# A change to a kernel

A Trainium2 kernel in Tile. Each change is traced through the code before it is run; then its result is given, and at the end why.

## The inputs

From the reference program:

~~~python
D_MODEL = 1024
BATCH = 1
SEQ = 256
DEPTH = 1
N_HEADS = 8
N_KV_HEADS = 2
HEAD_DIM = 64
WINDOW = 128
BLOCK = 128
ATTN_Q = N_HEADS * HEAD_DIM
ATTN_KV = N_KV_HEADS * HEAD_DIM
N_BUCKETS = 32
MAX_EXACT = N_BUCKETS // 2
MAX_DISTANCE = 128
GM_WIDTH = 512
GM_GROUPS = 4
GM_GROUP_DIM = GM_WIDTH // GM_GROUPS
GM_CHUNK = 128
IN_WIDTH = ATTN_Q + 2 * ATTN_KV + 2 * GM_WIDTH + 2 * D_MODEL
N_GROUPS = 4
EXPERTS_PER_GROUP = 8
N_EXPERTS = N_GROUPS * EXPERTS_PER_GROUP
TOP_K = 2
D_EXPERT = 512
MOE_BLOCK = 128
EPS = 1e-6
NEG = -1e30
DEPTH_2 = 2
CHUNK = 64
CONV_CH = 512
CONV_WIDTH = 3
GLA_HEADS = 4
GLA_DK = 64
GLA_DV = 128
GLA_KW = GLA_HEADS * GLA_DK
GLA_VW = GLA_HEADS * GLA_DV
GATE_RANK = 16
GATE_NORMALIZER = 16.0
GATE_LOG_MIN = -1.0
MIX_WIDTH = CONV_CH + GLA_VW
IN_WIDTH_2 = 3 * CONV_CH + 2 * GLA_KW + 2 * GLA_VW + GATE_RANK
D_FF = 2816
N_EXPERTS_2 = 8
D_FF_EXPERT = 2816
N_DENSE = (DEPTH_2 + 1) // 2
N_MOE = DEPTH_2 // 2
LN_EPS = 1e-5
RMS_EPS = 1e-6
def setup_inputs(seed=0):
    out = dict(first_inputs(seed))
    for name, value in second_inputs(seed + 1).items():
        if name != "x":
            out[name + "_2"] = value
    return out
def setup_inputs(seed=0):
    import zlib
    import numpy as np
    out = dict(_drawn_inputs(seed))
    spreads = {}
    factors = {'sinks': 4.456,
     'gm_ln_g': 3.038,
     'gm_ln_b': 2.764,
     'b_router_g': 8.0,
     'b_router_e': 3.885,
     'gk_b_2': 7.548,
     'gla_norm_w_2': 5.591}
    for name, (base, spread) in spreads.items():
        noise = np.random.default_rng([zlib.crc32(name.encode()), seed]).standard_normal(out[name].shape)
        drawn = base * np.exp(spread * noise) if base else spread * noise
        out[name] = jnp.asarray(drawn.astype(out[name].dtype))
    for name, factor in factors.items():
        out[name] = (out[name] * factor).astype(out[name].dtype)
    return out
~~~

## The kernel

This version passes the check below. Parts that the changes do not touch are left out, as marked.

~~~python
from contextlib import ExitStack
import numpy as np
import concourse.bass as bass
import concourse.tile as tile
from concourse import mybir
F32 = mybir.dt.float32
F32R = mybir.dt.float32r
BF16 = mybir.dt.bfloat16
I32 = mybir.dt.int32
U32 = mybir.dt.uint32
PSUM = bass.MemoryType.PSUM
DRAM = bass.MemoryType.DRAM
# ... lines 13 to 15 left out
P = 128
SEQ = 256
D = 1024
KD = D // P
# ... lines 20 to 44 left out
def laid_out(I):
# ... lines 46 to 51 left out
    def rows(a):
        return np.reshape(a, (1, -1))
# ... lines 54 to 63 left out
    put("sink", rows(I["sinks"][0]))
    put("br1", np.concatenate([rows(I["b_router_g"][0]), rows(I["b_router_e"][0])], axis=1))
# ... lines 66 to 82 left out
    gm[:, 0] = rows(I["gm_ln_g"][0])
    gm[:, 1] = rows(I["gm_ln_b"][0])
    gm[:, 2] = I["gm_w_s"][0].transpose(1, 0, 2).reshape(P, 512)
    gm[:, 3] = rows(I["gm_b_s"][0])
# ... lines 87 to 91 left out
class Build:
    def __init__(self, tc, es, ins, out, dbg=None):
        self.tc, self.nc, self.I, self.out, self.dbg = tc, tc.nc, ins, out, dbg
        self.es = es
        self.const = es.enter_context(tc.tile_pool(name="const", bufs=1))
        self.ringp = es.enter_context(tc.tile_pool(name="ring", bufs=1))
        self.ring = self.ringp.tile([P, RING * 4096], F32, name="w")
        self.free = list(range(2 * RING))
        self.extra = []
# ... lines 101 to 107 stand in the diff
        self.order = []
        self.last = {}
# ... lines 110 to 128 stand in the diff
            parts, half = self.tiles[key]
            slots = [[k] if half else [k, k ^ 1] for k in self.free
# ... lines 131 to 137 left out
            for view, src in parts:
                self.nc.sync.dma_start(view(t), src)
# ... lines 140 to 147 stand in the diff
        self.send()
    def ahead(self, i=None, most=RING):
        nc = self.nc
        n = next(k for k, j in enumerate(self.todo) if j >= (self.at if i is None else i))
        while self.nxt < len(self.todo) and self.nxt < n + min(most, AHEAD + 1):
# ... lines 153 to 155 left out
            _, key, part = self.jobs[k]
            if key not in self.live and k != i:
                break
            src = part(self.there(key))
# ... lines 160 to 169 left out
            nc.scalar.activation(shaped(hi), src, AF.Copy)
# ... lines 171 to 174 left out
            if self.last[key] == k:
                self.used(key)
    def run(self):
# ... lines 178 to 186 stand in the diff
            elif key is not None:
                run(self.there(key))
                if self.last[key] == self.at:
                    self.used(key)
                self.catch_up()
# ... lines 192 to 200 stand in the diff
            x[0] -= 1
    def settled(self, need):
        if any(need(i, c) for i, c in self.pending):
            self.catch_up(True)
    def finish(self):
        while self.chain:
            self.chain.pop(0)()
    def ps(self, tag="mm", name=None):
        return self.psum.tile([P, 512], F32, name=name or tag, tag=tag)
    def new_phase(self, name, cut=True):
        if self.phase is not None:
            self.phase.close()
        self.phase = ExitStack()
        if cut:
            pool = self.phase.enter_context(self.tc.tile_pool(name=name + "_w", bufs=1))
            self.cut = pool.tile([P, AHEAD + 1, 2, 1024], F32R, name="wh")
        self.pp = self.phase.enter_context(self.tc.tile_pool(name=name, bufs=1))
    def t(self, shape, name, dt=F32, bufs=None, tag=None):
        kw = {} if bufs is None else {"bufs": bufs}
        return self.pp.tile(shape, dt, name=name, tag=tag or name, **kw)
    def sm(self, shape, name, dt=F32):
        return self.small.tile(shape, dt, name=name, tag=name)
    def dump(self, name, ap):
        if self.dbg is not None:
# ... lines 225 to 229 left out
    def mm(self, out, lhsT, rhs, start, stop):
        self.nc.tensor.matmul(out, lhsT=lhsT, rhs=rhs, start=start, stop=stop)
# ... lines 232 to 236 left out
    def split(self, hi, lo, x):
        nc = self.nc
        nc.scalar.activation(hi, x, AF.Copy)
# ... lines 240 to 270 left out
        self.spare = "acc"
# ... lines 272 to 297 left out
    def transposed(self, hi, lo, A, B, tmp=None):
        nc = self.nc
        todo = []
        for g in range(KD // 2):
# ... lines 302 to 304 left out
            for a in range(2):
                j = jj + a
                src, dst = ps[:, a * 256:(a + 1) * 256], d[:, a, :]
                if g % 2 == 0:
                    nc.vector.tensor_scalar(out=dst, in0=src, scalar1=A[:, j:j + 1], scalar2=B[:, j:j + 1],
                                            op0=OP.mult, op1=OP.add)
                else:
                    nc.scalar.activation(dst, src, AF.Identity, scale=A[:, j:j + 1], bias=B[:, j:j + 1])
            if hi is not None:
                todo.append(lambda jj=jj, d=d: self.split(hi[:, jj:jj + 2, :], lo[:, jj:jj + 2, :], d))
                if len(todo) > 1:
                    todo.pop(0)()
        for f in todo:
            f()
        self.spare = "mm"
# ... lines 320 to 323 left out
    def setup(self):
        nc, I = self.nc, self.I
# ... lines 326 to 338 left out
        self.grow = [self.const.tile([P, D], F32, name=f"grow{i}") for i in range(2)]
        self.cs = self.const.tile([P, 16], F32, name="cs")
        self.gkw = self.const.tile([16, 2, 256], F32, name="gkw")
        self.ones = self.const.tile([P, P], F32, name="ones")
        nc.gpsimd.memset(self.ones, 1.0)
# ... lines 344 to 346 left out
        nc.scalar.activation(self.cs, self.tab("c"), AF.Silu)
        nc.vector.tensor_sub(self.upper, self.tab("tril"), self.ident)
    def ada_bias(self, i):
        ap = self.I["b_ada"][0:1, :] if i == 0 else self.I["ada_b_2"][i - 1:i, :]
        for k in range(2):
# ... lines 352 to 392 stand in the diff
                    self.pending.discard((i, c))
                s = self.sm([P, P], "ada_s")
                if c in (4, 5, 10, 11):
                    nc.vector.scalar_tensor_tensor(out=s, in0=ps[:, 0:P], scalar=1.0 if i > 0 else 0.0,
                                                   in1=self.bias_a[:, i % 2, c // 6 * 2 + c % 2, :],
                                                   op0=OP.add, op1=OP.add)
                    if i > 0:
                        nc.vector.tensor_scalar_mul(s, s, 1.0 / ALPHA)
                    dst = self.grow[0 if c < 10 else 1]
                    for g in range(4):
                        o = (c % 2) * 512 + g * P
                        nc.gpsimd.partition_broadcast(dst[:, o:o + P], s[32 * g:32 * g + 1, :])
                else:
                    nc.vector.tensor_copy(s, ps[:, 0:P])
                    self.later.append([1 if self.spare == "mm" else 4, lambda: cols(c, s)])
            def cols(c, s):
                self.pending.discard((i, c))
                ps = self.ps(self.spare)
                self.transpose(ps[:, 0:P], s)
                k = slice(c * 4, c * 4 + 4)
# ... lines 413 to 419 stand in the diff
        sh, sc = self.mod[i][:, o:o + 8], self.mod[i][:, o + 8:o + 16]
        self.settled(lambda k, c: k == i and c // 6 == which - 1 and c % 6 < 4)
        A = self.sm([P, 8], "ss_a")
        nc.vector.tensor_mul(A, sc, g)
        if b is None:
# ... lines 425 to 436 left out
    def rel_bias_step(self, k):
# ... lines 438 to 440 left out
        for half in range(2):
            n, lt = self.rel_n[k % 2][:, half], self.rel_l[k % 2][:, half]
            q = self.pos[:, SEQ:].rearrange("p (b i q) -> p b i q", b=2, i=4)[:, blk, 2 * half:2 * half + 2, q0:q0 + nq]
            nc.gpsimd.tensor_tensor(out=n.rearrange("p i (q s) -> p i q s", q=nq),
                                    in0=q.unsqueeze(3).to_broadcast([P, 2, nq, ns]),
                                    in1=self.npk[:, 0:ns].unsqueeze(1).unsqueeze(1).to_broadcast([P, 2, nq, ns]),
                                    op=OP.add)
            nc.scalar.activation(lt, n, AF.Sign, bias=th[:, 0:1])
            nc.vector.scalar_tensor_tensor(out=lt, in0=n, scalar=th[:, 1:2], in1=lt, op0=OP.is_lt, op1=OP.is_equal)
    def rel_bias_rows(self, k):
        blk, nq, ns, q0 = (1, 2, 256, 2 * k) if k < 4 else (0, 4, 128, 4 * (k - 4))
        ps = self.ps()
# ... lines 453 to 455 left out
        self.nc.scalar.activation(dst, ps.rearrange("p (q s) -> p q s", q=nq), AF.Copy)
# ... lines 457 to 472 left out
    def first_block(self):
        nc, I, J = self.nc, self.I, self.job
# ... lines 475 to 484 left out
        def wjob(c, m, evac):
            def split(t):
                return view(t, c)[:, :, m * P:(m + 1) * P]
            def run(wh, wl):
                ps = self.ps()
                self.mm3([(ps[:, 0:SEQ], (wh[:, j, :], wl[:, j, :]), (self.hh[:, j, :], self.hl[:, j, :]),
                           j == 0, j == KD - 1) for j in range(KD)], 1)
                evac(ps[:, 0:SEQ])
            J(run, ("win", c), split)
        def qjob(i):
            def split(t):
                return view(t, 0).rearrange("p j (two h d) -> p j two h d", two=2, d=64)[:, :, :, i, :]
            def run(wh, wl):
                ps = self.ps()
                self.mm3([(ps[:, 0:SEQ], (wh[:, j, :], wl[:, j, :]), (self.hh[:, j, :], self.hl[:, j, :]),
                           j == 0, j == KD - 1) for j in range(KD)], 1)
                nc.scalar.activation(self.qT[:, i, :], ps[:, 0:SEQ], AF.Copy)
            J(run, ("win", 0), split)
        def gvjob(c, n0, dst0):
            box = {}
            for half in range(2):
                def split(t, half=half):
                    return view(t, c)[:, 4 * half:4 * half + 4, n0:n0 + 256]
                def run(wh, wl, half=half):
                    if half == 0:
                        box["ps"] = [self.ps(), self.ps()]
                    self.mm3([(box["ps"][t][:, 0:256], [h[:, half * 4 + jj, t * P:(t + 1) * P] for h in (self.hh, self.hl)],
                               (wh[:, jj, :], wl[:, jj, :]), half == jj == 0, half * 4 + jj == KD - 1)
                              for jj in range(4) for t in range(2)], 0)
                    if half == 1:
                        for t in range(2):
                            nc.scalar.activation(self.gv[:, t, dst0:dst0 + 256], box["ps"][t][:, 0:256],
                                                 AF.Gelu_apprx_tanh)
# ... lines 518 to 522 left out
        def xn(t):
# ... lines 524 to 526 left out
        step, rows = self.rel_bias_step, self.rel_bias_rows
# ... lines 528 to 602 left out
        def softmax(blk):
# ... lines 604 to 614 left out
            def last():
                nc.scalar.activation(e, e, AF.Exp)
                nc.vector.tensor_add(d, d, e)
                nc.vector.reciprocal(d, d)
                nc.gpsimd.tensor_tensor(out=s, in0=s, in1=d.unsqueeze(2).to_broadcast([P, 8, n]), op=OP.mult)
# ... lines 620 to 643 left out
        def gm_w():
# ... lines 645 to 647 left out
            tril = self.tab("tril").unsqueeze(1).to_broadcast([P, 4, P])
# ... lines 649 to 666 left out
        def ya_split():
            ya = self.t([P, 3, 4, SEQ], "yas", F32R, tag="s")
            self.yah, self.yal, self.ybl = ya[:, 0], ya[:, 1], ya[:, 2]
            self.split(self.yah, self.yal, self.ya)
        def yb_split():
            self.ybh = self.t([P, 4, SEQ], "ybh", F32R, tag="xn1")
            self.split(self.ybh, self.ybl, self.gu)
        def steps():
            self.chain += [lambda: gm_ln(0), lambda: gm_ln(1), gm_w, lambda: scores1(0), lambda: scores1(1), turn_v]
            self.chain += [lambda: scores0(0), lambda: scores0(1), lambda: gm_mix(0), lambda: gm_mix(1)]
            self.chain += softmax(1) + softmax(0) + [ya_begin] + attend(1) + attend(0) + [ya_split, yb_split]
# ... lines 678 to 681 left out
        def sig(dst, m):
            return lambda ps: nc.scalar.activation(dst()[:, m, :], ps, AF.Copy)
        def sigmoid(g, a, b):
            nc.scalar.activation(g[:, a:b, :], g[:, a:b, :], AF.Sigmoid)
        sga, sgb = lambda: self.sga, lambda: self.sgb
# ... lines 687 to 693 stand in the diff
        gvjob(3, 0, 256)
        J(steps)
# ... lines 696 to 702 stand in the diff
        for m in range(2):
# ... lines 704 to 710 stand in the diff
        self.ada_jobs(0, [10])
        for m in range(2):
            wjob(7, m, sig(sgb, 6 + m))
        self.ada_jobs(0, [11])
# ... lines 715 to 722 left out
        def merge_job(key, q):
            def split(t):
                return t.rearrange("p (i n) -> p i n", i=4)[:, :, q * 256:(q + 1) * 256]
            def run(wh, wl):
                yh, yl = (self.yah, self.yal) if key == "pa" else (self.ybh, self.ybl)
                ps = self.ps()
                self.mm3([(ps[:, a * 256:(a + 1) * 256], [w[:, i, a * P:(a + 1) * P] for w in (wh, wl)],
                           (yh[:, i, :], yl[:, i, :]), a == i == 0, a == 1 and i == 3)
                          for a in range(2) for i in range(4)], 1)
                sl = slice(2 * q, 2 * q + 2)
                ps = ps.rearrange("p (a b) -> p a b", a=2)
                if key == "pa":
                    nc.vector.tensor_mul(self.sga[:, sl, :], self.sga[:, sl, :], ps)
                else:
                    nc.vector.tensor_mul(self.sgb[:, sl, :], self.sgb[:, sl, :], ps)
                    nc.gpsimd.tensor_add(self.sga[:, sl, :], self.sga[:, sl, :], self.sgb[:, sl, :])
                    self.later.append([1, lambda: self.split(self.mh[:, sl, :], self.ml[:, sl, :], self.sga[:, sl, :])])
            J(run, key, split)
        for q in range(4):
            merge_job("pa", q)
            if q % 2 == 0:
                self.ada_jobs(1, [q // 2])
# ... lines 745 to 749 left out
        for q in range(4):
            merge_job("pb", q)
            if q == 0:
                self.ada_jobs(1, [2])
        def out_jobs(key, w, lhs, kt, order):
            for n, c in enumerate(order):
# ... lines 756 to 758 left out
                for i in range(4):
                    def split(t, i=i):
                        return t.rearrange("p (i n) -> p i n", i=4)[:, i:i + 1, :]
                    def run(wh, wl, kk=c * 4 + i, first=n == i == 0, last=n * 4 + i == kt - 1):
                        if first:
                            self.acc = [self.ps("acc") for _ in range(4)]
                        xh, xl = lhs(kk)
                        self.mm3([(self.acc[t * 2 + h], [x[:, t * P:(t + 1) * P] for x in (xh, xl)],
                                   [w[:, 0, h * 512:(h + 1) * 512] for w in (wh, wl)], first, last)
                                  for t in range(2) for h in range(2)], 0)
# ... lines 769 to 773 left out
    def logits(self, hT, name, n, w):
        nc = self.nc
        c0, g = COL[name].start, P // w
        ps, pt = self.ps(), self.ps()
# ... lines 778 to 780 left out
        sums, L = self.sm([P, 512], "sv"), self.t([P, 2, n], "lg")
# ... lines 782 to 809 left out
        ps = self.ps()
# ... lines 811 to 856 left out
        ps = self.ps()
# ... lines 858 to 875 left out
        ps = self.ps()
# ... lines 877 to 879 left out
    def first_moe(self):
        nc, I, J = self.nc, self.I, self.job
        box = {}
        def rows():
            xn = self.t([P, 2, D], "mxn", tag="mxt", bufs=2)
            box["lp"] = self.t([P, 2, 8], "lp")
            nc.gpsimd.memset(box["lp"], -BIG)
            return [xn[:, t, :] for t in range(2)]
        def route():
            xn, lp = self.xn, box["lp"]
# ... lines 890 to 931 left out
        self.slots = slots
# ... lines 933 to 936 left out
        def gather(b):
            Pm = box["Pm"]
            XT = self.t([P, KD, 4, C1], "mxt", bufs=2)
            for jj in range(0, KD, 2):
# ... lines 941 to 947 left out
                for a in range(2):
                    j = jj + a
                    nc.vector.tensor_scalar(out=XT[:, j].rearrange("p e s -> p (e s)"), in0=ps[:, a * 256:(a + 1) * 256],
                                            scalar1=self.mA[:, j:j + 1], scalar2=self.mB[:, j:j + 1],
                                            op0=OP.mult, op1=OP.add)
            self.batch = getattr(self, "batch", {})
            self.batch[b] = (Pm, XT)
        def combine(e):
            PT, Yh, Yl = self.pend.pop(e)
            for t in range(2):
                for Y in (Yh, Yl):
                    for dh in range(2):
                        r = slice(64 * dh, 64 * dh + 64)
                        self.mm(self.acc[t * 2 + dh], PT[r, t * P:(t + 1) * P], Y[r, :],
                                e == 0 and Y is Yh, e == NE1 - 1 and Y is Yl)
        def many():
            def body(e, rk, w):
                XY = self.t([P, 2, D], "ov_x", tag="mxt", bufs=2)
                X, Y = XY[:, 0, :].rearrange("p (j s) -> p j s", j=KD), XY[:, 1, :]
                for base in (C1, C1 + P):
                    Pt = [self.t([P, P], f"ov_p{t}", tag="mH", bufs=2) for t in range(2)]
                    PT = self.t([P, 256], "ov_pt", tag="mPT", bufs=2)
# ... lines 970 to 972 left out
                    for nm in ("w_gate", "w_up"):
                        ps = self.ps()
                        for j in range(KD):
                            wt = self.t([P, FE1], "ov_wt", tag="mYl", bufs=2)
# ... lines 977 to 979 left out
                        gu.append(ps)
                    s, HT = (self.t([P, 512], f"ov_{x}", tag="mYh", bufs=2) for x in ("s", "ht"))
                    self.ov_hidden(gu[0], gu[1], 512, s, HT)
                    for h in range(2):
                        sl = slice(h * 512, (h + 1) * 512)
                        ps = self.ps()
                        for i in range(4):
                            wt = self.t([P, 512], "ov_wt", tag="mYl", bufs=2)
# ... lines 988 to 991 left out
                    for t in range(2):
                        for h in range(2):
                            sl = slice(h * 512, (h + 1) * 512)
                            ps = self.ps()
                            self.mm(ps, PT[:, t * P:(t + 1) * P], Y[:, sl], True, True)
                            y = self.t([P, 512], "ov_s", tag="mYh", bufs=2)
# ... lines 998 to 1004 stand in the diff
        J(lambda: setattr(self, "pend", {}))
        J(lambda: gather(0))
        J(lambda: self.weights())
        J(many)
        J(lambda: setattr(self, "acc", [self.ps("acc") for _ in range(4)]))
        for e in range(NE1):
# ... lines 1011 to 1019 left out
            def proj(t, e=e, a=0, half=0, box=box):
# ... lines 1021 to 1024 left out
                w3 = t.rearrange("p (j n) -> p j n", j=4)
                for jj in range(4):
                    j = half * 4 + jj
                    for fh in range(2):
                        self.mm(ps[64 * fh:64 * fh + 64, a * 256:(a + 1) * 256], XT[:, j, e % 4, :],
                                w3[:, jj, fh * 256:(fh + 1) * 256], j == 0, j == KD - 1)
                if half == 0:
                    return
                if a == 0:
                    box["s"] = self.t([P, 256], "msg", bufs=2)
                    nc.scalar.activation(box["s"], ps[:, 0:256], AF.Silu)
                else:
                    H = self.t([P, 256], "mH", bufs=2)
                    nc.vector.tensor_mul(H, box["s"], ps[:, 256:512])
                    box["H"] = H
            def middle(e=e, box=box):
# ... lines 1041 to 1048 left out
                PT = self.t([P, 256], "mPT", F32R, bufs=2)
                nc.scalar.activation(PT, ps[:, 0:256], AF.Copy)
# ... lines 1051 to 1058 left out
                HT = self.t([P, 2, 2, C1], "mHT", bufs=2)
                nc.vector.tensor_copy(HT.rearrange("p a b c -> p (a b c)"), ps[:, 0:256])
                box["HT"] = HT
            def down(t, e=e, half=0, box=box):
                w3 = t.rearrange("p (i n) -> p i n", i=2)
# ... lines 1064 to 1066 left out
                for ii in range(2):
                    i = half * 2 + ii
                    for dh in range(2):
                        self.mm(ps[64 * dh:64 * dh + 64, :], box["HT"][:, i % 2, i // 2, :],
                                w3[:, ii, dh * 512:(dh + 1) * 512], i == 0, i == 3)
                if half == 0:
                    return
                Yh = self.t([P, 512], "mYh", F32R, bufs=2)
                Yl = self.t([P, 512], "mYl", F32R, bufs=2)
                nc.scalar.activation(Yh, ps, AF.Copy, scale=box["ws"])
# ... lines 1077 to 1083 left out
            if e % 4 == 2 and e < NE1 - 4:
                J(lambda b=e // 4 + 1: places(b))
                J(lambda b=e // 4 + 1: gather(b))
# ... lines 1087 to 1093 stand in the diff
            self.xn = xn() if xn else [self.t([P, D], f"xn{t}") for t in range(2)]
# ... lines 1095 to 1101 stand in the diff
        A, B = self.scale_shift(l + 1, which, self.tab(g[0]), None if b is None else self.tab(b[0]))
        self.ahead()
        self.transposed(hi, lo, A, B, tmp)
        self.gain(self.xn, g[1], None if b is None else b[1])
    def gain(self, xn, g, b):
# ... lines 1107 to 1109 left out
        if b is not None:
            rb = self.t([P, D], "row_b")
            self.bcast_row(rb, b)
        for t in range(2):
            nc.gpsimd.tensor_mul(self.x[t], xn[t], rg)
            if b is not None:
                nc.gpsimd.tensor_add(self.x[t], self.x[t], rb)
    def mixer(self, l):
        nc, I, J = self.nc, self.I, self.job
        w = I["w_in_2"][l]
        def begin():
# ... lines 1121 to 1126 left out
                g, b = ("final_g", I["final_g"].unsqueeze(0)), None
            else:
# ... lines 1129 to 1135 stand in the diff
        for c in range(6):
            self.weight(("win2", l, c), [(lambda t: t.rearrange("p (j n) -> p j n", j=KD),
                                          w[:, c * 512:(c + 1) * 512].rearrange("(j p) n -> p j n", p=P))])
        def wjob(c, m, n, evac):
            def split(t):
# ... lines 1141 to 1143 left out
            def run(wh, wl):
                ps = self.ps()
                o = ps[0:n, 0:SEQ]
                self.mm3([(o, (wh[:, j, :], wl[:, j, :]), (self.uh[:, j, :], self.ul[:, j, :]), j == 0, j == KD - 1)
                          for j in range(KD)], 1)
                evac(o)
            J(run, ("win2", l, c), split)
        def vjobs():
            box = {}
            for q in range(4):
                def split(t, q=q):
                    return t.rearrange("p (j n) -> p j n", j=KD)[:, 2 * q:2 * q + 2, :]
                def run(wh, wl, q=q):
                    if q == 0:
                        box["ps"] = [self.ps(), self.ps()]
                    self.mm3([(box["ps"][t], [u[:, 2 * q + jj, t * P:(t + 1) * P] for u in (self.uh, self.ul)],
                               (wh[:, jj, :], wl[:, jj, :]), q == jj == 0, 2 * q + jj == KD - 1)
                              for jj in range(2) for t in range(2)], 0)
                    if q == 3:
                        self.v2 = self.t([P, 2, 512], "v2", tag="xn0")
                        for t in range(2):
                            nc.scalar.activation(self.v2[:, t, :], box["ps"][t], AF.Copy)
                J(run, ("win2", l, 4), split)
        def glow(o):
            self.gl = self.t([16, SEQ], "gl")
            nc.vector.tensor_copy(self.gl, o)
            self.chain += gate()
# ... lines 1171 to 1190 left out
        def decayed():
# ... lines 1192 to 1203 left out
            def last():
                nc.scalar.activation(self.t1, self.t1, AF.Exp)
                nc.gpsimd.tensor_mul(self.t1, self.t1, self.k2)
                self.dec = self.t([P, 8], "dec")
                nc.scalar.activation(self.dec.unsqueeze(2), bl, AF.Exp)
# ... lines 1209 to 1212 left out
                ps = box["ps"] = [self.ps(), self.ps()]
# ... lines 1214 to 1281 left out
        def gated():
# ... lines 1283 to 1287 left out
            def split():
                yh, yl = self.t([P, 4, SEQ], "ygh", F32R, tag="xn0"), self.t([P, 4, SEQ], "ygl", F32R, tag="row_b")
                self.split(yh, yl, self.y[:, 4:8, :])
                self.yc = [self.t([P, 4, SEQ], "ych", F32R, tag="o"), self.t([P, 4, SEQ], "ycl", F32R, tag="xn1")]
                self.yg = [yh, yl]
            return [lambda: y(0), lambda: y(1), split]
        def conv(m):
            def f(o):
# ... lines 1296 to 1299 left out
                for k in (1, 2):
                    c = (2 - k) * 4 + m
                    nc.vector.scalar_tensor_tensor(out=y[:, k:], in0=z[:, :SEQ - k], scalar=w[:, c:c + 1], in1=y[:, k:],
                                                   op0=OP.mult, op1=OP.add)
            return f
        def conv_out(m):
            def f(o):
                nc.vector.tensor_mul(self.y[:, m, :], self.y[:, m, :], o)
                self.chain.append(lambda: self.split(self.yc[0][:, m, :], self.yc[1][:, m, :], self.y[:, m, :]))
            return f
        def ev(name, m, f=AF.Copy):
# ... lines 1311 to 1320 left out
        def steps(f):
            def g():
                self.chain += f()
# ... lines 1324 to 1326 left out
        for m in range(2):
            wjob(3, m, P, ev("q2", m))
# ... lines 1329 to 1344 stand in the diff
        steps(gated)
        for m in range(4):
# ... lines 1347 to 1349 left out
    def ffn(self):
        nc, I, J = self.nc, self.I, self.job
        wg, wu, wd = I["ffn_w_gate_2"][0], I["ffn_w_up_2"][0], I["ffn_w_down_2"][0]
        def begin():
            self.uh = self.t([P, KD, SEQ], "uh", F32R)
            self.ul = self.t([P, KD, SEQ], "ul", F32R)
# ... lines 1356 to 1362 stand in the diff
            n = min(512, FF2 - c * 512)
            nm = n // P
# ... lines 1365 to 1370 left out
            for m in range(nm):
                for a, key in enumerate(("fg", "fu")):
                    def split(t, n=n, m=m):
                        return t[:, :KD * n].rearrange("p (j n) -> p j n", j=KD)[:, :, m * P:(m + 1) * P]
                    def run(wh, wl, m=m, a=a, box=box, nm=nm):
                        if a == 0:
                            if m == 0:
                                box["Hl"] = self.t([P, 4, SEQ], "fHl", F32R, bufs=2)
                                box["Hh"] = self.t([P, 4, SEQ], "fHh", F32R, bufs=2)
                        ps = self.ps()
                        self.mm3([(ps[:, 0:256], (wh[:, j, :], wl[:, j, :]), (self.uh[:, j, :], self.ul[:, j, :]),
                                   j == 0, j == KD - 1) for j in range(KD)], 1)
                        if a == 0:
                            box["s"] = self.t([P, SEQ], "fs", bufs=2)
                            nc.scalar.activation(box["s"], ps[:, 0:256], AF.Silu)
                        else:
                            H = self.t([P, SEQ], "fH", bufs=2)
# ... lines 1388 to 1394 stand in the diff
                def run(wh, wl, m=m, c=c, box=box):
                    k = c * 4 + m
                    if k == 0:
                        self.acc = [self.ps("acc") for _ in range(4)]
                    H, Hh = box["Hl"], box["Hh"]
                    self.mm3([(self.acc[t * 2 + h], [x[:, m, t * P:(t + 1) * P] for x in (Hh, H)],
                               [w[:, 0, h * 512:(h + 1) * 512] for w in (wh, wl)], k == 0, k == NF - 1)
                              for t in range(2) for h in range(2)], 0)
                J(run, ("fd", c), split)
    def second_moe(self):
        nc, I, J = self.nc, self.I, self.job
        wg, wu, wd = I["moe_w_gate_2"][0], I["moe_w_up_2"][0], I["moe_w_down_2"][0]
        NC = 6
        def rows():
            xn = self.t([P, 2, D], "nxn", tag="nxtl")
            return [xn[:, t, :] for t in range(2)]
        def begin():
# ... lines 1412 to 1415 left out
            nc.scalar.activation(self.nxh[0], self.xn[0], AF.Copy)
            self.transposed(None, hT, self.mA, self.mB)
            nc.vector.tensor_sub(self.nxl[0], self.xn[0], self.nxh[0].bitcast(F32))
            nc.scalar.activation(self.nxh[1], self.xn[1], AF.Copy)
            nc.gpsimd.tensor_sub(self.nxl[1], self.xn[1], self.nxh[1].bitcast(F32))
            L = self.logits(hT, "wr2", NE2, 32)
            v, f = self.top2(L, "t2")
            self.dispatch(v, f, NE2)
            for t in range(2):
                nc.scalar.activation(self.x[t], self.xn[t], AF.Copy)
# ... lines 1426 to 1428 left out
        def places(b):
            Pm = [self.t([P, 2, C2], f"np{t}", F32R, bufs=2) for t in range(2)]
# ... lines 1431 to 1474 left out
        def proj_jobs(e, c, box):
            n = min(512, FF2 - c * 512)
            nj = 1024 // n
            for a, key in enumerate(("g2", "u2")):
                for q in range(KD // nj):
                    def split(t, n=n, q=q, nj=nj):
                        q = q % (1024 // n)
                        return t.rearrange("p (j n) -> p j n", n=n)[:, q * nj:(q + 1) * nj, :]
                    def run(wh, wl, a=a, q=q, nj=nj, n=n):
                        _, Xh, Xl = self.batch[e // 2]
                        s0 = slice((e % 2) * C2, (e % 2) * C2 + C2)
                        if q == 0:
                            box[a] = self.ps()
                        self.mm3([(box[a][:, 0:n], [x[:, q * nj + jj, s0] for x in (Xh, Xl)],
                                   (wh[:, jj, :], wl[:, jj, :]), q == jj == 0, q * nj + jj == KD - 1)
                                  for jj in range(nj)], 0)
                        if q == KD // nj - 1:
                            if a == 0:
                                box["s"] = self.t([P, 512], "ns")
                                nc.scalar.activation(box["s"][:, 0:n], box[0][:, 0:n], AF.Silu)
                            else:
                                box["H"] = self.t([P, 512], "nH", bufs=2)
                                nc.vector.tensor_mul(box["H"][:, 0:n], box["s"][:, 0:n], box[1][:, 0:n])
                    J(run, (key, e, c, q * n // 1024), split)
        def turn(e, c, box):
            n = min(512, FF2 - c * 512)
            def run():
                ps = self.ps()
                for i in range(n // P):
                    self.transpose(ps[:, i * P:(i + 1) * P], box["H"][:, i * P:(i + 1) * P])
                hi = self.t([P, 512], "nTh", F32R)
                lo = self.t([P, 512], "nTl", F32R)
                nc.scalar.activation(hi[:, 0:n], ps[:, 0:n], AF.Copy)
                nc.vector.tensor_sub(lo[:, 0:n], ps[:, 0:n], hi[:, 0:n].bitcast(F32))
                box["T"] = (hi, lo)
            J(run)
        def down_jobs(e, c, box, eb):
            n = min(512, FF2 - c * 512)
            nm = n // P
            for m in range(nm):
                def split(t, m=m):
                    return t.rearrange("p (i n) -> p i n", i=2)[:, m % 2:m % 2 + 1, :]
                def run(wh, wl, m=m):
                    k = c * 4 + m
                    if k == 0:
                        eb["Y"] = [self.ps("acc"), self.ps("acc")]
                    hi, lo = box["T"]
                    self.mm3([(eb["Y"][h], [x[:, m * P:(m + 1) * P] for x in (hi, lo)],
                               [w[:, 0, h * 512:(h + 1) * 512] for w in (wh, wl)], k == 0, k == FF2 // P - 1)
                              for h in range(2)], 0)
                J(run, ("d2", e, c, m // 2), split)
        def weights_of_slots(e, eb):
            def run():
                Pm = self.batch[e // 2][0]
                ps = self.ps()
                for t in range(2):
                    self.mm(ps[:, 256:256 + NE2], Pm[t][:, e % 2, :].bitcast(F32), self.W[:, t, :], t == 0, t == 1)
                for t in range(2):
                    self.transpose(ps[:, t * P:(t + 1) * P], Pm[t][:, e % 2, :].bitcast(F32))
                PT = self.t([P, 256], "nPT", F32R, bufs=2)
                nc.scalar.activation(PT, ps[:, 0:256], AF.Copy)
                ws = self.sm([P, 1], "mws")
                nc.vector.tensor_copy(ws, ps[:, 256 + e:257 + e])
                eb["PT"], eb["ws"] = PT, ws
# ... lines 1539 to 1550 left out
        def combine(e, eb):
            def run():
                Yh, Yl = eb["Yh"]
                for t in range(2):
                    for h in range(2):
                        sl = slice(h * 512, (h + 1) * 512)
                        ps = self.ps()
                        self.mm(ps, eb["PT"][:, t * P:(t + 1) * P], Yh[:, sl], True, False)
                        self.mm(ps, eb["PT"][:, t * P:(t + 1) * P], Yl[:, sl], False, True)
                        dst = self.x[t][:, sl]
                        nc.vector.tensor_add(dst, dst, ps)
            J(run)
        def many():
            def body(e, rk, w):
                Pt = self.t([P, 2, P], "ov_p", tag="nPT", bufs=2)
                X = self.t([P, KD, P], "ov_x", tag="row_g")
                PT = self.t([P, 256], "ov_pt", tag="nPT", bufs=2)
                ws = self.t([P, 1], "ov_ws")
                self.ov_gather(rk, w, C2, [Pt[:, t, :] for t in range(2)], self.nxh, self.nxl, X, PT, ws)
                acc = [self.ps("acc"), self.ps("acc")]
                s = self.t([P, 512], "ov_s", tag="nH", bufs=2)
# ... lines 1572 to 1575 left out
                for c in range(NC):
# ... lines 1577 to 1584 left out
                    for h in range(2):
                        for i in range(n // P):
                            k = c * 4 + i
                            product(acc[h], HT[:, i * P:(i + 1) * P],
# ... lines 1589 to 1591 left out
                for h in range(2):
                    sl = slice(h * 512, (h + 1) * 512)
                    nc.vector.scalar_tensor_tensor(out=Y[:, sl], in0=acc[h], scalar=ws, in1=self.grow[1][:, sl],
                                                   op0=OP.mult, op1=OP.mult)
                for t in range(2):
                    for h in range(2):
                        sl = slice(h * 512, (h + 1) * 512)
                        ps = self.ps()
# ... lines 1600 to 1606 stand in the diff
        J(first)
        prev = None
        waiting = None
        for e in range(NE2):
            eb = {}
            for c in range(NC):
                n = min(512, FF2 - c * 512)
                for half in range(n // 256):
                    rows = slice(half * 512, half * 512 + (512 if n == 512 else D))
                    for key, w in (("g2", wg), ("u2", wu)):
                        self.weight((key, e, c, half), [(lambda t, n=n: t.rearrange("p (j n) -> p j n", n=n),
                                                         w[e][rows, c * 512:c * 512 + n].rearrange("(j p) n -> p j n", p=P))],
# ... lines 1619 to 1622 left out
            for c in range(NC):
                box = {}
                proj_jobs(e, c, box)
                if e == c == 0:
                    J(lambda: self.settled(lambda _, c: c > 9))
# ... lines 1628 to 1631 left out
                if prev is not None:
# ... lines 1633 to 1639 left out
                if c == 1 and waiting is not None:
                    combine(*waiting)
                    waiting = None
                if more and c == NC - 3:
                    J(lambda b=e // 2 + 1: self.chain.extend([lambda: places(b), lambda: None] + gather(b)))
                prev = (e, c, box, eb)
        down_jobs(*prev)
        def end(eb=prev[3]):
# ... lines 1648 to 1651 left out
            y = [self.sm([P, 512], "sv") for _ in range(2)]
# ... lines 1653 to 1718 left out
~~~

## The check

Each version is built for the chip and then run in the instruction-level simulator with its race detector on. The run must end, and the outputs must be finite and agree with the reference within bounds. A version can fail by a data race, a semaphore race, a deadlock, NaN or inf, wrong values, a read of memory that it has not written, or a refusal by the build. The simulator fills memory that was never written with NaN and refuses most reads of bytes that still belong to an earlier tile. Tile gives a tile its slot at its first write; tiles of one tag take their slots in the order in which the code first writes them, while other ready work may be reordered; a deadlock over slots is found when the kernel is built.

## Change 1, to the kernel above

~~~diff
--- before.py
+++ after.py
@@ -101,7 +101,6 @@
         self.psum = es.enter_context(tc.tile_pool(name="psum", bufs=4, space=PSUM))
         self.dram = es.enter_context(tc.tile_pool(name="scratch", bufs=1, space=DRAM))
         self.small = es.enter_context(tc.tile_pool(name="small", bufs=2))
-        self.accp = es.enter_context(tc.tile_pool(name="accp", bufs=1))
         self.phase = None
         self.jobs = []
         self.tiles = {}
@@ -110,19 +109,18 @@
         self.live = {}
         self.sent = 0
         self.later = []
-        self.slow = []
         self.chain = []
         self.spare = "mm"
         self.walls = []
         self.pending = set()
     def weight(self, key, parts, half=False):
         self.tiles[key] = parts, half
-    def job(self, run, key=None, split=None, slow=False):
+    def job(self, run, key=None, split=None):
         if key is not None:
             if key not in self.last:
                 self.order.append(key)
             self.last[key] = len(self.jobs)
-        self.jobs.append((run, key, "slow" if slow else split))
+        self.jobs.append((run, key, split))
     def send(self):
         while self.sent < len(self.order):
             key = self.order[self.sent]
@@ -140,8 +138,6 @@
             self.live[key] = t, slots[0]
             self.sent += 1
     def there(self, key):
-        while key not in self.live:
-            self.slow.pop(0)()
         return self.live[key][0]
     def used(self, key):
         self.free += self.live.pop(key)[1]
@@ -178,9 +174,7 @@
         self.todo = [i for i, j in enumerate(self.jobs) if callable(j[2])]
         self.parts, self.nxt = {}, 0
         for self.at, (run, key, split) in enumerate(self.jobs):
-            if split == "slow":
-                run(self.there(key), lambda key=key: self.used(key))
-            elif split is not None:
+            if split is not None:
                 self.ahead(self.at)
                 run(*self.parts.pop(self.at))
                 self.catch_up()
@@ -192,9 +186,8 @@
             else:
                 run()
     def catch_up(self, all=False):
-        for tasks, n in ((self.chain, 0 if all else 2), (self.slow, len(self.slow) if all else 3)):
-            for _ in range(min(n, len(tasks))):
-                tasks.pop(0)()
+        for _ in range(0 if all else min(2, len(self.chain))):
+            self.chain.pop(0)()
         while all and self.later or self.later and self.later[0][0] <= 0:
             self.later.pop(0)[1]()
         for x in self.later:
@@ -352,41 +345,24 @@
             o = (4 + 6 * k) * 512
             self.nc.gpsimd.dma_start(self.bias_a[0:P:32, i % 2, 2 * k:2 * k + 2, :],
                                      ap[:, o:o + 1024].rearrange("o (c g n) -> (o g) c n", g=4, n=P))
-    def ada_jobs(self, i, chunks, vector=False):
+    def ada_jobs(self, i, chunks):
         nc = self.nc
         w = self.I["w_ada"][0] if i == 0 else self.I["ada_w_2"][i - 1]
         for c in chunks:
             key = ("ada", i, c)
             self.weight(key, [(lambda t: t.rearrange("p (j n) -> p j n", j=KD),
                                w[:, c * 512:(c + 1) * 512].rearrange("(j p) n -> p j n", p=P))])
-            def run(t, done=None, c=c):
+            def run(t, c=c):
                 self.pending.add((i, c))
                 if c == 0 and i > 0:
                     self.ada_bias(i)
                 w3 = t.rearrange("p (j n) -> p j n", j=KD)
                 o = 0 if i == 0 else 8
-                if vector:
-                    def mul(j):
-                        nc.scalar.activation(w3[:, j, :], w3[:, j, :], AF.Copy, scale=self.cs[:, o + j:o + j + 1])
-                    def add(n):
-                        nc.gpsimd.tensor_add(w3[:, 0:n, :], w3[:, 0:n, :], w3[:, n:2 * n, :])
-                    def last():
-                        acc = self.accp.tile([P, 512], F32, name="ada_acc", tag="ada_acc")
-                        nc.gpsimd.tensor_add(acc, w3[:, 0, :], w3[:, 1, :])
-                        done()
-                        self.later.append([4, lambda: sums(c, acc)])
-                    self.slow += [lambda j=j: mul(j) for j in range(KD)] + [lambda: add(4), lambda: add(2), last]
-                else:
-                    ps = self.ps(self.spare)
-                    for j in range(KD):
-                        for g in range(4):
-                            self.mm(ps[32 * g:32 * g + 32, 0:P], self.cs[:, o + j:o + j + 1].to_broadcast([P, 32]), w3[:, j, g * P:(g + 1) * P],
-                                    j == 0, j == KD - 1)
-                    rows(c, ps)
-            def sums(c, acc):
                 ps = self.ps(self.spare)
-                for g in range(4):
-                    self.mm(ps[32 * g:32 * g + 32, 0:P], self.ones[:, 0:32], acc[:, g * P:(g + 1) * P], True, True)
+                for j in range(KD):
+                    for g in range(4):
+                        self.mm(ps[32 * g:32 * g + 32, 0:P], self.cs[:, o + j:o + j + 1].to_broadcast([P, 32]), w3[:, j, g * P:(g + 1) * P],
+                                j == 0, j == KD - 1)
                 rows(c, ps)
             def rows(c, ps):
                 if c in (4, 5, 10, 11):
@@ -413,7 +389,7 @@
                 nc.vector.scalar_tensor_tensor(out=self.mod[i][:, k], in0=ps[:, 0:P:32],
                                                scalar=1.0 if c in (2, 3, 8, 9) else 0.0,
                                                in1=self.tab(f"ada_b{i}")[:, k], op0=OP.add, op1=OP.add)
-            self.job(run, key, slow=vector)
+            self.job(run, key)
     def scale_shift(self, i, which, g, b=None):
         nc = self.nc
         o = 0 if which == 1 else 24
@@ -687,7 +663,7 @@
         wjob(1, 2, gelu_evac(0))
         wjob(1, 3, gelu_evac(1))
         wjob(2, 0, gelu_evac(2))
-        self.ada_jobs(0, [4], True)
+        self.ada_jobs(0, [4])
         wjob(2, 1, gelu_evac(3))
         gvjob(2, 256, 0)
         J(self.rel_bias_load)
@@ -696,7 +672,7 @@
         self.ada_jobs(0, [5])
         wjob(3, 2, sig(sga, 0))
         wjob(3, 3, sig(sga, 1))
-        self.ada_jobs(0, [6], True)
+        self.ada_jobs(0, [6])
         for m in range(4):
             wjob(4, m, sig(sga, 2 + m))
         self.ada_jobs(0, [7])
@@ -704,7 +680,7 @@
             wjob(5, m, sig(sga, 6 + m))
         for m in range(2):
             wjob(5, 2 + m, sig(sgb, m))
-        self.ada_jobs(0, [8], True)
+        self.ada_jobs(0, [8])
         for m in range(4):
             wjob(6, m, sig(sgb, 2 + m))
         self.ada_jobs(0, [9])
@@ -998,7 +974,7 @@
                             nc.vector.tensor_mul(y, ps, self.grow[1][:, sl])
                             nc.vector.tensor_add(self.x[t][:, sl], self.x[t][:, sl], y)
             self.overflow(NE1, C1, body)
-        self.enter("moe1", 0, True, rows, 1, [3, 4])
+        self.enter("moe1", 0, True, rows, [(1, [3, 4])])
         J(route)
         J(lambda: places(0))
         J(lambda: self.counts())
@@ -1087,7 +1063,7 @@
             for half in range(2):
                 J(lambda t, f=down, half=half: f(t, half=half), ("d", e, half))
         J(lambda: combine(NE1 - 1))
-    def enter(self, name, grow, rms, xn, i, chunks):
+    def enter(self, name, grow, rms, xn, chunks):
         def begin():
             self.settled(lambda _, c: c // 2 == (2 + 3 * grow))
             self.new_phase(name, name != "moe1")
@@ -1095,7 +1071,8 @@
             self.add_normed(self.acc, self.grow[grow], self.xn, RMS_EPS if rms else LN_EPS / ALPHA ** 2, rms)
         self.walls.append(len(self.jobs))
         self.job(begin)
-        self.ada_jobs(i, chunks)
+        for i, c in chunks:
+            self.ada_jobs(i, c)
         for t in range(2):
             self.job(lambda t=t: self.turn(t))
     def modulated(self, l, which, g, b, hi, lo, tmp=None):
@@ -1129,7 +1106,7 @@
                 g, b = ("ln2_g0", I["ln2_g_2"][0:1, :]), ("ln2_b0", I["ln2_b_2"][0:1, :])
             tmp = self.t([P, KD, SEQ], "u_tmp", tag="y")
             self.modulated(l, 1, g, b, self.uh, self.ul, lambda g: tmp[:, 2 * g:2 * g + 2, :])
-        self.enter(f"mix{l}", 1, l == 0, None, l + 1, [6, 7])
+        self.enter(f"mix{l}", 1, l == 0, None, ([(1, [6, 7, 8])], [(2, [4, 5, 6, 7])])[l])
         J(begin)
         self.weight(("win2", l, 6), [(lambda t: t[:, 0:KD * 16].rearrange("p (j n) -> p j n", j=KD),
                                       w[:, 3072:3088].rearrange("(j p) n -> p j n", p=P))])
@@ -1329,16 +1306,14 @@
         for m in range(2):
             wjob(3, 2 + m, P, ev("k2", m))
         steps(decayed)
-        self.ada_jobs(l + 1, ([5], [8])[l], True)
+        self.ada_jobs(l + 1, ([5], [8])[l])
         vjobs()
         steps(recurrence)
-        self.ada_jobs(l + 1, ([8], [9])[l], True)
+        self.ada_jobs(l + 1, [9])
         for m in range(4):
             wjob(1, m, P, ev("z", m))
         for m in range(4):
             wjob(2, m, P, conv(m))
-        if l == 0:
-            self.ada_jobs(1, [9], True)
         J(alloc_sg)
         for m in range(4):
             wjob(5, m, P, ev("sg", m, AF.Silu))
@@ -1356,7 +1331,7 @@
             tmp = [self.t([P, 4, SEQ], "u_tmp", tag="fHl", bufs=2) for _ in range(2)]
             self.modulated(0, 2, ("ln1_g0", I["ln1_g_2"][0:1, :]), ("ln1_b0", I["ln1_b_2"][0:1, :]),
                            self.uh, self.ul, lambda g: tmp[g // 2][:, g % 2 * 2:g % 2 * 2 + 2, :])
-        self.enter("ffn", 0, False, None, 1, [10, 11])
+        self.enter("ffn", 0, False, None, [(1, [10, 11]), (2, [0, 1])])
         J(begin)
         NF = FF2 // P
         for c in range(6):
@@ -1388,7 +1363,7 @@
                             nc.vector.tensor_mul(H, box["s"], ps[:, 0:256])
                             self.split(box["Hh"][:, m, :], box["Hl"][:, m, :], H)
                     J(run, (key, c), split)
-            self.ada_jobs(2, ([0, 1], [2], [3], [4], [5], [])[c], True)
+            self.ada_jobs(2, ([2], [3], [], [], [], [])[c])
             for m in range(nm):
                 def split(t, m=m, nm=nm):
                     return t[:, :nm * D].rearrange("p (i n) -> p i n", i=nm)[:, m:m + 1, :]
@@ -1600,7 +1575,7 @@
                         self.mm(ps, PT[:, t * P:(t + 1) * P], Y[:, sl], True, True)
                         nc.vector.tensor_add(self.x[t][:, sl], self.x[t][:, sl], ps)
             self.overflow(NE2, C2, body)
-        self.enter("moe2", 0, False, rows, 2, [10, 11])
+        self.enter("moe2", 0, False, rows, [(2, [10, 11])])
         J(begin)
         J(lambda: places(0))
         J(lambda: self.counts())
~~~

### Trace

1. Hunks in order.
 - `accp` pool (one `[P,512]` tag), `self.slow` and the `slow=` argument of `job` go away.
 - `there` loses its loop that popped slow tasks.
 - `run` loses the `"slow"` branch.
 - `catch_up` drains only `chain`, then `later`.
 - `ada_jobs` keeps only the matmul form; `sums` and its use of `self.ones` go.
 - Chunks 4, 6, 8 of layer 0 become plain jobs.
 - `enter` takes a list of `(i, chunks)`; four callers change.
 - Mixer chunks move: `[6,7,8]` or `[4,5,6,7]` at entry, then `[5]` or `[8]`, then `[9]`.
 - ffn entry gains `(2,[0,1])`; its loop keeps `[2]` and `[3]` only.
 Touched: PSUM tags `mm` and `acc`, small tag `ada_s` (2 slots), `mod`, `grow`, `bias_a`, ring slots.

2. Is every chunk still produced exactly once? Layer 0: 4 to 11 stand in the printed lines and 0 to 3 lie in lines left out, which the diff does not alter. Layer 1: 0 and 1 (`[q // 2]` at q=0 and q=2), 2, then `[3,4]` at moe1, `[6,7,8]` at mix0, `[5]`, `[9]`, and `[10,11]` at ffn. That is twelve. Layer 2: `[0,1]` at ffn, 2, 3, `[4,5,6,7]` at mix1, `[8]`, `[9]`, `[10,11]` at moe2. Twelve again, none double.

3. Does each consumer come after its producer?
 - mix0 calls `scale_shift(1,1)`, chunks 0..3, the last at moe1 entry.
 - ffn calls `scale_shift(1,2)`, chunks 6..9, all inside mix0.
 - mix1 calls `scale_shift(2,1)`, chunks 0..3, all inside ffn.
 - moe2's modulation needs layer 2's 6..9, all inside mix1.
 `settled` flushes `later` when a needed chunk is still in `pending`. With `all=True` the new `range(0 if all ...)` pops no chain task, as before, and the `while all and self.later` loop empties `later`. Nothing the old slow list held can be missing.

4. `grow` is single. Chunks 4 and 5 write `grow[0]`, 10 and 11 write `grow[1]`. Could an early write destroy a value still wanted? `grow[0]` is read in `begin` of moe1, ffn and moe2, through `self.add_normed(self.acc, self.grow[grow], ...)`. Layer 1's 4 runs after moe1's `begin`, its 5 in mix0, before ffn's. Layer 2's 4 and 5 now run after mix1's `begin`, which reads `grow[1]`, and before moe2's. For `grow[1]`, 10 and 11 of layer 1 still follow mix0's `begin`, and moe1's overflow body reads layer 0's value before that. All orders survive, and Tile orders the accesses themselves.

5. `bias_a[:, i % 2]`: `ada_bias(2)` fires at `c == 0 and i > 0`, now at ffn entry, into index 0. Layer 0's readers of index 0 (4, 5, 10, 11) finished by moe1. Layer 1's 10 and 11 at ffn use index 1. Layer 2's 4 reads index 0 in mix1, after the load. For layer 0's chunk 4, which reads the bias a few jobs sooner, the load stands in lines left out.

6. `there` now returns `self.live[key][0]` at once. Could a key be absent? `order` follows first use, and `send` issues in that order. The old path kept a tile until `done()`, several jobs later; now `if self.last[key] == self.at: self.used(key)` frees it in the same job and `used` belongs to the code that calls `send`. Around ada 4 the only partly used earlier key is `("win", 2)`; in ffn, all `fg`/`fu` jobs of the block precede the ada job. So slots are freed sooner than before. The slot test itself is in lines 131 to 137, left out.

7. The call `run(self.there(key))` matches `def run(t, c=c)`. The old third argument `True` is gone from every printed caller, and `enter` has five arguments after self, matching all four printed calls. The tuple-unpacked `for i, c in chunks` passes a list as `chunks`; `run` binds its own `c=c`, and `i` is the parameter of that `ada_jobs` call.

8. Matmul form: `ps[32 * g:32 * g + 32, 0:P]`, stationary `cs` broadcast to 32 columns, moving 128 columns, j from 0 to 7. Four groups are open in one bank at once. Does one group's start at j=0 clear another's bits? The Trainium skill's PSUM page gives the zero region as bank by written quadrants, and calls groups in different quadrants independent. g=0..3 are four separate quadrants, so each accumulates its eight products. Operands are float32 in SBUF and the output is PSUM, legal for TensorE. The result is the same dot product that the multiply-and-add tree gave.

9. `ada_s` has two slots. In `rows`, a chunk outside (4,5,10,11) keeps `s` until `cols`, queued with 4 when `spare` is `"acc"`. Mix0 entry now runs three such chunks. By hand: 6 queued at 4, `catch_up` makes it 3; 7 queued, giving 2 and 3; 8 calls `self.sm` with both slots still awaiting `cols`. Then 1, 2, 3. The `turn` jobs have no key, so no `catch_up`. The first `wjob` brings 6 to 0, the second runs `cols(6)`. So s8's first write precedes in the code the transpose that frees s6. Is this a cycle?

10. s8's writer is `nc.vector.tensor_copy(s, ps[:, 0:P])`, and it waits for the transpose in `cols(6)`. That transpose needs s6 (written), the identity, and a PSUM tile of the then current `spare`. `transposed` ends with `self.spare = "mm"`, so the tag is `mm`. Earlier `mm` tiles include those of the first two mixer jobs; these depend on `uh`/`ul`, hence on modulation from chunks 0..3, not on chunk 8. The delayed copy holds one `acc` bank. The printed `acc` groups after it, the later output accumulators among them, come after `cols(6)` in code. No edge leads back, and other ready work may pass a waiting write. The next `ada_s`, chunk 5, comes after `cols(6)` too. The loop does not close, though this is the tightest place; tiles in `turn` are in lines left out.

11. The other entries: mix1's 4 and 5 release `s` through `partition_broadcast` at once, so only 6 and 7 stay open. ffn's 10 and 11 likewise, leaving 0 and 1. Chunk 2 follows many ffn jobs. With `spare == "mm"` the delay is 1, so two at most.

12. PSUM `mm` during `vjobs`: two banks are held over q=0..3. In mix1 chunk 8's `cols` takes a third and evacuates it at once. Chunk 5 in mix0 has no `cols`. Recurrence is queued after `vjobs`, and chunk 9 writes and evacuates its bank in one job. The old `sums` took the same tag in this region, so demand is not higher in kind. SBUF only shrinks, by `accp`.

13. Weighing: coverage, order, ring and operand checks close. The riskiest new access is s8's write at mix0 entry, the third live `ada_s` tile; it closes because `cols(6)` depends only on s6 and an `mm` bank, with `self.spare = "mm"` set first. Forecast: the version should pass, with a slot deadlock as the main remaining doubt.

Verdict before the run: it passes the check (chance of passing: 77 in 100).

### Result

The version deadlocked.

~~~text
DeadlockException: Deadlock detected!
Tile ada_s_5946 (needed by I-5947, InstTensorCopy from kernel.py::382) is waiting for a slot of tag 'ada_s' (without tag= or offset=, a tile's tag is its name) of pool 'small' (bufs=2); all of that tag's slots are held by ada_s_5874, ada_s_5910.
If the tiles on a line above must be live at the same time, raise bufs= for their tag or give some of them another tag.
  line 1688, in kernel: with tile.TileContext(nc) as tc, tc.manual_schedule(), ExitStack() as es:
~~~

## Trying a fix

The message says that `ada_s_5946`, written by an `InstTensorCopy`, waits while two other `ada_s` tiles hold both slots of pool `small`. Only `(1, [6, 7, 8])`, new at mix0 entry, writes three such tiles through `tensor_copy` before any `cols` runs, as step 9 counts; chunk 8 is the third. Step 10 wrongly lets later Vector work pass the blocked copy. The message prints `tc.manual_schedule()`, so each engine likely keeps code order. Modulation's Vector operations follow that copy and make `uh`/`ul`. The first two mixer jobs' matmuls need these and precede `cols(6)`'s transpose on TensorE, which alone frees the first slot. One repair writes chunk 8's tile after `cols(6)`. Beside chunk 5 it does, without more buffers. The other printed entries leave at most two tiles open.

~~~diff
--- before.py
+++ after.py
@@ -1107,5 +1107,5 @@
             tmp = self.t([P, KD, SEQ], "u_tmp", tag="y")
             self.modulated(l, 1, g, b, self.uh, self.ul, lambda g: tmp[:, 2 * g:2 * g + 2, :])
-        self.enter(f"mix{l}", 1, l == 0, None, ([(1, [6, 7, 8])], [(2, [4, 5, 6, 7])])[l])
+        self.enter(f"mix{l}", 1, l == 0, None, ([(1, [6, 7])], [(2, [4, 5, 6, 7])])[l])
         J(begin)
         self.weight(("win2", l, 6), [(lambda t: t[:, 0:KD * 16].rearrange("p (j n) -> p j n", j=KD),
@@ -1307,5 +1307,5 @@
             wjob(3, 2 + m, P, ev("k2", m))
         steps(decayed)
-        self.ada_jobs(l + 1, ([5], [8])[l])
+        self.ada_jobs(l + 1, ([5, 8], [8])[l])
         vjobs()
         steps(recurrence)
~~~

Only chunks 6 and 7 now stay open at mix0 entry, and both are transposed before chunk 5 writes. Chunk 5 frees its slot through `partition_broadcast`; chunk 8 is transposed before chunk 9, and still before ffn reads layer 1's chunks 6 to 9. The new risk is a PSUM bank for `cols(8)` during `vjobs`, which mix1 already asks for in the same place, and one extra `catch_up` that advances the decay chain. A second hidden deadlock remains possible. Chance of passing: 82 in 100.

The patched version passed the check.

The pass confirms that mix0 builds and runs once only chunks 6 and 7 stand at its entry; it does not test the bank that `cols(8)` takes during `vjobs` by itself, and the patched version was not run on a chip. The patch cures the fault. It gives up chunk 8's new place at that entry but keeps its matmul form. Raising `bufs=2` of pool `small`, which the message offers, was not tried.

## Why change 1 failed

The rule, from the message and the check's text, is that a tile waits at its first write for a slot of its tag. Here the release of chunk 6's tile stands later in the code than chunk 8's copy, behind work that itself follows that copy. The message names the tag and its holders, not the rest of the cycle; that VectorE keeps its code order is read from its `tc.manual_schedule()`, and the lines of `turn` are left out. Before the change, the entry of mix0 ran `[6, 7]`, so the two slots of `ada_s` were enough while both `cols` were put off.

On a chip. The build stops while the instructions are being ordered, so no program exists and nothing reaches a chip.

The trace in hindsight. Step 10 went wrong. Step 9 had counted exactly and had placed the release of chunk 6 after the second mixer job. Step 10 then dismissed it with "No edge leads back, and other ready work may pass a waiting write".

It assumed, without closing it on any line, that later VectorE work would overtake the blocked copy. It followed the data of `uh`/`ul` to chunks 0..3 but not to the engine that makes part of them. `transposed` prints `nc.vector.tensor_scalar(out=dst, in0=src, ...)`, on the same engine as the copy and later in the code.

The plain count of three live tiles against `bufs=2`, where the old entry had two, was the evidence to keep. The remark, made again in step 13, that `cols(6)` needs only s6 and an `mm` bank leaves out what stands before it in issue order. Step 11's two-at-most counts for the other entries hold.

To carry over. When a change adds a job to a run of jobs whose last reader is put off, count the tiles of that tag live at each new allocation against `bufs`. If they exceed it, check that the release comes earlier in code than the new tile's first write, without relying on work on the same engine to overtake it.
